# A change to a kernel

A Trainium2 kernel in raw Bass. Each change is traced through the code before it is run; then its result is given, and at the end why.

## The inputs

From the reference program:

~~~python
D_MODEL = 1024
BATCH = 1
SEQ = 2048
DEPTH = 2
CHUNK = 64
N_A_LAYERS = DEPTH // 2
N_B_LAYERS = DEPTH - N_A_LAYERS
RET_HEADS = 4
RET_QK_DIM = D_MODEL // RET_HEADS
RET_V_DIM = 2 * RET_QK_DIM
RET_WIDTH = RET_HEADS * RET_V_DIM
SWA_HEADS = 16
SWA_KV_HEADS = 2
SWA_GROUP = SWA_HEADS // SWA_KV_HEADS
SWA_HEAD_DIM = 64
SWA_WIDTH = SWA_HEADS * SWA_HEAD_DIM
WINDOW = 128
WINDOW_CHUNKS = WINDOW // CHUNK
ROPE_THETA = 10000.0
EPS = 1e-6
NEG_INF = -1e30
kernel_name = "yoco_retention_swa_sink_hybrid"
_drawn_inputs = setup_inputs
def setup_inputs(seed: int = 0) -> dict:
    key = jax.random.key(seed)
    ks = jax.random.split(key, 12)
    f32 = jnp.float32
    x = jax.random.normal(ks[0], (BATCH, SEQ, D_MODEL), f32)
    ret_norm = 1.0 + 0.02 * jax.random.normal(ks[1], (N_A_LAYERS, D_MODEL), f32)
    ret_w_in = jax.random.normal(ks[2], (N_A_LAYERS, D_MODEL, 2 * D_MODEL + 2 * RET_WIDTH), f32) * D_MODEL ** -0.5
    ret_w_out = jax.random.normal(ks[3], (N_A_LAYERS, RET_WIDTH, D_MODEL), f32) * RET_WIDTH ** -0.5
    kv_norm = 1.0 + 0.02 * jax.random.normal(ks[4], (D_MODEL,), f32)
    w_kv = jax.random.normal(ks[5], (D_MODEL, 2 * SWA_KV_HEADS * SWA_HEAD_DIM), f32) * D_MODEL ** -0.5
    swa_norm = 1.0 + 0.02 * jax.random.normal(ks[6], (N_B_LAYERS, D_MODEL), f32)
    swa_w_in = jax.random.normal(ks[7], (N_B_LAYERS, D_MODEL, 2 * SWA_WIDTH), f32) * D_MODEL ** -0.5
    swa_sinks = 2.0 + jax.random.normal(ks[8], (N_B_LAYERS, SWA_HEADS), f32)
    swa_w_out = jax.random.normal(ks[9], (N_B_LAYERS, SWA_WIDTH, D_MODEL), f32) * SWA_WIDTH ** -0.5
    final_norm = 1.0 + 0.02 * jax.random.normal(ks[10], (D_MODEL,), f32)
    return {"x": x, "ret_norm": ret_norm, "ret_w_in": ret_w_in, "ret_w_out": ret_w_out,
            "kv_norm": kv_norm, "w_kv": w_kv, "swa_norm": swa_norm, "swa_w_in": swa_w_in,
            "swa_sinks": swa_sinks, "swa_w_out": swa_w_out, "final_norm": final_norm}
def setup_inputs(seed=0):
    import zlib
    import numpy as np
    out = dict(_drawn_inputs(seed))
    spreads = {}
    factors = {'kv_norm': 8.0, 'swa_norm': 8.0, 'swa_sinks': 8.0, 'final_norm': 2.923}
    for name, (base, spread) in spreads.items():
        noise = np.random.default_rng([zlib.crc32(name.encode()), seed]).standard_normal(out[name].shape)
        drawn = base * np.exp(spread * noise) if base else spread * noise
        out[name] = __import__('jax').numpy.asarray(drawn.astype(out[name].dtype))
    for name, factor in factors.items():
        out[name] = (out[name] * factor).astype(out[name].dtype)
    return out
~~~

## The kernel

This version passes the check below. Parts that the changes do not touch are left out, as marked.

~~~python
from contextlib import ExitStack
import numpy as np
import concourse.bass as bass
from concourse import mybir
F32 = mybir.dt.float32
F32R = mybir.dt.float32r
I32 = mybir.dt.int32
ALU = mybir.AluOpType
ACT = mybir.ActivationFunctionType
AX_X = mybir.AxisListType.X
P = 128
SEQ, D = 2048, 1024
BT = 512
BLOCKS = SEQ // BT
TT = BT // P
KT = D // P
HEADS, DK, DV = 4, 256, 512
RC = 256
SH, SKV, SD = 16, 2, 64
CH = 64
NCH = BT // CH
EPS = 1e-6
X_ORDER = (4, 5, 6, 7, 0, 1, 2, 3)
NEG = -1e30
CHUNK = 2048
HEAD_CHUNKS = 8
POST_CHUNKS = 14
KV, Q0, Q1, O0 = 0, 1, 5, 10
GATE_CHUNK = [3, 3, 4, 4, 7, 7, 8, 9]
HALF_CHUNKS = (8, 9)
STEP_CHUNK = {0: 6, 3: 7, 7: 8, 10: 9, 12: 10, 15: 11}
BLOCK_CHUNKS = HEADS * HEAD_CHUNKS + POST_CHUNKS
class Count:
    def __init__(self, sem, head=0, post=0, unit=1, credit=0):
        self.sem, self.head, self.post = sem, head, post
        self.unit, self.credit = unit, credit
        self.total = HEADS * head + post
class Place:
    def __init__(self, section, b=0, h=None):
        self.section, self.b, self.h = section, b, h
    def __call__(self, c, n):
        if self.section == "start":
            return n * c.unit
        base = c.credit + n
        if self.section == "post":
            base += HEADS * c.head
        assert base > 0
        value = self.b * (c.total * c.unit) + base * c.unit
        if self.section == "head" and c.head:
            value = value + self.h * (c.head * c.unit)
        return value
def build(nc, x, x_t, stream, rope_a, rope_b, mask, ident, ret_cols, gains, sinks, fnorm, out):
    with ExitStack() as ctx:
        def sb(name, shape, dt=F32):
            return ctx.enter_context(nc.sbuf_tensor(name, shape, dt))
        def count(name, **kw):
            return Count(ctx.enter_context(nc.semaphore(name)), **kw)
        ps = ctx.enter_context(nc.psum_tensor("ps", [P, 8, 512], F32))
# ... lines 59 to 62 left out
        split_w = nc.dram_tensor("split_w", [BLOCK_CHUNKS * P, 2, CHUNK], F32, kind="Internal").ap()
# ... lines 64 to 67 left out
        kwin = sb("kwin", [P, SKV, 10, CH])
# ... lines 69 to 77 left out
        nprev = sb("nprev", [P, 1])
# ... lines 79 to 94 left out
        mx = sb("mx", [P, 4])
        mxs = sb("mxs", [P, 4])
        nm = sb("nm", [P, 2, 4])
# ... lines 98 to 116 left out
        on = ff[:, 0:2048].rearrange("p (t e) -> p t e", t=TT)
# ... lines 118 to 120 left out
        qt = ff[:, 0:4096].rearrange("p (i n f c) -> p i n f c", i=2, n=NCH, f=4)
        sgt = ff[:, 4096:8192].rearrange("p (f t) -> p f t", f=KT)
        probs = ff[:, 8192:9216].rearrange("p (a j k) -> p a j k", a=2, j=4)
# ... lines 124 to 222 left out
        qk_masked = count("qk_masked", post=2)
        mx_done = count("row_max", post=16)
# ... lines 225 to 227 left out
        e_done = count("exps", post=16)
# ... lines 229 to 244 left out
        INITS, CONSTS = 6, 4
        passed = ctx.enter_context(nc.semaphore("waits_passed"))
        block = ctx.enter_context(nc.Block())
        def chunk_view(c, kt):
            return [w[c % 2].rearrange("p (k n) -> p k n", k=kt) for w in (whi, wlo)]
        def chunk_gain(n):
            c = n - HEADS * HEAD_CHUNKS
            if c < 0 or c >= O0:
                return None
            if c == KV:
                return 1, 0, KT, CHUNK
            if c in (Q0, Q0 + 1, Q1, Q1 + 1):
                return 2, 4 * ((c - Q0) % 2), 4, CHUNK
            return 2, 0, KT, CHUNK // 2 if c in HALF_CHUNKS else CHUNK
        @block.sync
        def _(sp):
            sp.dma_start(gain[:, :, :], gains).then_inc(gain_loaded.sem, 16)
            def width(n):
                return CHUNK // 2 if n - HEADS * HEAD_CHUNKS in HALF_CHUNKS else CHUNK
            def raw_source(n):
                post = n - HEADS * HEAD_CHUNKS
                row = n - (post > HALF_CHUNKS[0])
                first = CHUNK // 2 if post == HALF_CHUNKS[1] else 0
                return stream[row * P:(row + 1) * P, first:first + width(n)]
            def store_chunk(n):
                sp.wait_ge(w_ready[n % 2].sem, 16 * (n // 2 + 1))
                sp.dma_start(split_w[n * P:(n + 1) * P, :, 0:width(n)],
                             whl[n % 2][:, :, 0:width(n)].bitcast(F32)).then_inc(w_stored[n % 2].sem, 16)
            for n in range(BLOCK_CHUNKS):
# ... lines 274 to 276 left out
                if n == 0:
                    for dst, src in ((idt[:, :], ident), (rcol[:, :], ret_cols), (tri[:, :], mask), (sink[:, :, :], sinks)):
                        sp.dma_start(dst, src).then_inc(consts.sem, 16)
                if n >= 1:
                    store_chunk(n - 1)
            store_chunk(BLOCK_CHUNKS - 1)
            for i in range(2):
                sp.wait_ge(w_stored[i].sem, 16 * (BLOCK_CHUNKS // 2))
            def load_split(at, c, src, width):
                sp.wait_ge(w_used.sem, at(w_used, c - 1))
                sp.dma_start(whl[c % 2][:, :, 0:width].bitcast(F32), src).then_inc(w_ready[c % 2].sem, 16)
            with sp.Fori(1, BLOCKS) as b:
                with sp.Fori(0, HEADS) as h:
# ... lines 290 to 297 left out
        def _(pool):
# ... lines 299 to 302 left out
            pool.memset(ones[:, :], 1.0).then_inc(inits.sem, 1)
            pool.memset(nprev[:, :], NEG).then_inc(inits.sem, 1)
            pool.wait_ge(mhalf_set.sem, 1)
            pool.wait_ge(gain_loaded.sem, 16)
            def x_root(n):
                cols = slice(4, 16) if n else slice(0, 4)
                pool.wait_ge(xms_done.sem, n + 1)
                pool.tensor_tensor(xall[:, cols], xms[:, cols], mhalf[:, cols], ALU.pow).then_inc(xrstd_done.sem, 1)
            def h_root(at, n):
                pool.wait_ge(ms_done.sem, at(ms_done, n))
                pool.tensor_tensor(rstd[:, :], ms[:, :], mhalf[:, 0:4], ALU.pow).then_inc(rstd_done.sem, 1)
# ... lines 314 to 328 left out
            def o_root(at):
                pool.wait_ge(o_var.sem, at(o_var, 1))
                pool.tensor_tensor(ors[:, :], ov2[:, :], mhalf[:, 0:4], ALU.pow).then_inc(o_rstd.sem, 1)
# ... lines 332 to 359 left out
        def _(pe):
            def three(dst, lhs, rhs, start, stop):
                pe.matmul(dst, lhs[0], rhs[0], start=start, stop=False)
                pe.matmul(dst, lhs[0], rhs[1], start=False, stop=False)
                return pe.matmul(dst, lhs[1], rhs[0], start=False, stop=stop)
            def over_tokens(t, bank, c, width, xs, first_kt, kts, start, stop):
                w = chunk_view(c, kts)
                for k in range(kts):
                    tok = slice(t * P, (t + 1) * P)
                    mm = three(ps[:, bank, 0:width], [v[:, first_kt + k, tok] for v in xs],
                               [v[:, k, 0:width] for v in w], start and k == 0, stop and k == kts - 1)
                return mm
            xs = [xhi, xlo]
            def w_wait(at, c):
                pe.wait_ge(w_ready[c % 2].sem, at(w_ready[c % 2], c // 2 + 1))
            def next_rms_row(at, bank):
                pe.wait_ge(xdiag_done.sem, at(xdiag_done, 1))
                for t in range(TT):
                    mm = pe.matmul(ps[:, bank, t * P:(t + 1) * P], rdiag[:, t, :], idt[:, :], start=True, stop=True)
                mm.then_inc(xrow_mm.sem, 1)
            def one_block(b, first, last):
# ... lines 381 to 428 left out
                    def update(c, times=1):
                        for d in range(2):
                            for k in range(2):
                                t = 2 * c + k
                                mm = three(ps[:, 2 * c + d, :], [v[:, t, d * P:(d + 1) * P] for v in kthl],
                                           [v[:, t, :] for v in vhl], k == 0, k == 1)
                            if first and c == 0 and d == 0:
                                mm.then_inc(o_cross.sem, 1)
                        mm.then_inc(u_mm.sem, times)
                    def cross(t):
                        for d in range(2):
                            mm = three(ps[:, 4 + t, :], [v[:, d, t * P:(t + 1) * P] for v in qhl],
                                       [v[:, d, :] for v in rhl], d == 0, False)
                        return mm
                    def inner(t, alone=False):
                        c = t // 2
                        for k in range(t % 2 + 1):
                            mm = three(ps[:, 4 + t, :], [v[:, c, k, (t % 2) * P:(t % 2 + 1) * P] for v in shl],
                                       [v[:, 2 * c + k, :] for v in vhl], alone and k == 0, k == t % 2)
                        mm.then_inc(o_mm.sem, 1)
# ... lines 449 to 465 left out
                    def transpose_y(t):
                        pe.wait_ge(y_done.sem, at(y_done, t + 1))
                        for e in range(4):
                            tr = pe.transpose(ps[:, 4 + t, e * P:(e + 1) * P], on[:, t, e * P:(e + 1) * P], idt[:, :])
                        tr.then_inc(yt_mm.sem, 1)
# ... lines 471 to 493 left out
                if first:
                    one_head(0, True)
                with pe.Fori(1 if first else 0, HEADS) as h:
                    one_head(h)
# ... lines 498 to 507 left out
                for k in range(KT):
                    if k in (0, 4, 5, 6, 7):
                        pe.wait_ge(x_lo.sem, at(x_lo, max(k + 1, 4)))
                    for t in range(TT):
                        mm = three(ps[:, t, 0:256], [v[:, k, t * P:(t + 1) * P] for v in xs],
# ... lines 513 to 515 left out
                def query_tile(i, half, t):
                    mm = over_tokens(t, (4 if i == 0 else 0) + t, Q0 + half, BT, xs, 4 * half, 4, half == 0, half == 1)
                    if half == 1 and t < 3:
                        mm.then_inc(q2_mm.sem, 1)
                    elif t == 3:
                        mm.then_inc(w_used.sem, 1)
                def transpose_q(i, t):
                    pe.wait_ge(q2_rot.sem, at(q2_rot, 2 * (4 * i + t + 1)))
                    for f in range(4):
                        tr = pe.transpose(ps[:, (4 if i == 0 else 0) + t, f * P:(f + 1) * P],
                                          qrot[:, f * P:(f + 1) * P], idt[:, :])
                    tr.then_inc(q2_tr.sem, 1)
# ... lines 528 to 536 left out
                for t in range(TT):
                    mm = pe.matmul(ps[:, 1, t * P:(t + 1) * P], rdiag[:, t, :], idt[:, :], start=True, stop=True)
                mm.then_inc(rrow_mm.sem, 1)
                w_wait(at, Q0 + 2 - 1)
# ... lines 541 to 547 left out
                def gate_half(f, half):
                    c = GATE_CHUNK[f]
                    if half == 0 and GATE_CHUNK[f - 1] != c:
                        w_wait(at, c)
                    width = CHUNK // 2 if c in HALF_CHUNKS else CHUNK
                    w = [v[c % 2][:, 0:width].rearrange("p (k n) -> p k n", k=KT) for v in (whi, wlo)]
                    col = 0 if c in HALF_CHUNKS else (f % 2) * P
                    for k in range(4 * half, 4 * half + 4):
                        mm = three(ps[:, f % 4, :], [v[:, k, col:col + P] for v in w],
                                   [v[:, k, :] for v in xs], k == 0, k == KT - 1)
                    if half == 1:
                        mm.then_inc(g2_mm.sem if f in (0, 2, 4) else w_used.sem, 1)
                for f in range(4):
                    if f == 0:
                        pe.wait_ge(k_win.sem, at(k_win, 4))
                    if f == 1:
                        pe.wait_ge(rrow_done.sem, at(rrow_done, 1))
                    gate_half(f, 0)
                    gate_half(f, 1)
                    if f == 0:
                        transpose_q(0, 3)
                def scores(s):
                    i, n = divmod(s, NCH)
                    if n == 0:
                        pe.wait_ge(q2_out.sem, at(q2_out, 4 * (i + 1)))
                    if s >= 2:
                        pe.wait_ge(e_done.sem, at(e_done, s - 1))
                    step = 6 if n % 2 else 5
                    for r in range(2):
                        mm = pe.matmul(ps[:, 4 + s % 2, r * 256:(r + 1) * 256],
                                       qt[:, i, n, 2 * r:2 * r + 2, :].rearrange("p f c -> p (f c)"),
                                       kwin[:, :, n // 2:n // 2 + step + 1:step, :], start=True, stop=True)
                    mm.then_inc(qk.sem, 1)
                def transpose_p(s):
                    pe.wait_ge(p_done.sem, at(p_done, s + 1))
                    if s >= 1:
                        pe.wait_ge(pt_lo.sem, at(pt_lo, s))
                    for j in range(4):
                        tr = pe.transpose(ps[:, 6, j * P:(j + 1) * P], probs[:, s % 2, j, :], idt[:, :])
                    tr.then_inc(p_tr.sem, 1)
                def values(s):
                    n = s % NCH
                    pe.wait_ge(pt_lo.sem, at(pt_lo, s + 1))
                    if s >= 1:
                        pe.wait_ge(y2.sem, at(y2, 2 * s))
                    if s == 0:
                        pe.wait_ge(v_win.sem, at(v_win, 2))
                    three(ps[:, 7, :], [vwin[:, w, n % 2, n // 2, :] for w in range(2)],
                          [v[:, s % 2, :] for v in pthl], True, True).then_inc(pv.sem, 1)
                def window_out(n, half, t):
                    w = chunk_view(2 * half + n, 4)
                    for k in range(4):
                        mm = three(ps[:, 4 * n + t, :], [v[:, 4 * half + k, t * P:(t + 1) * P] for v in y2hl],
                                   [v[:, k, :] for v in w], half == 0 and k == 0, half == 1 and k == 3)
                    if t == 3:
                        mm.then_inc(w_used.sem, 1)
                    elif half == 1:
                        mm.then_inc(o2_mm.sem, 1)
                def filler(s):
                    if s == 0:
                        w_wait(at, Q1)
                    if s < 2:
                        pe.wait_ge(g2_scaled.sem, at(g2_scaled, 2 * s + 2))
                        query_tile(1, 0, 2 * s)
                        query_tile(1, 0, 2 * s + 1)
                    elif s < 6:
                        if s == 2:
                            w_wait(at, Q1 + 2 - 1)
                        query_tile(1, 1, s - 2)
                    elif s < 14:
                        f, half = divmod(s - 6 + 8, 2)
                        if half == 0:
                            pe.wait_ge(q2_out.sem, at(q2_out, f + 1))
                        gate_half(f, half)
                    else:
                        if s == 14:
                            w_wait(at, O0)
                            pe.wait_ge(y2_lo.sem, at(y2_lo, 4))
                        pe.wait_ge(g2_scaled.sem, at(g2_scaled, s - 14 + 5))
                        window_out(0, 0, s - 14)
                for s in range(16 + 2):
                    if s < 16:
                        scores(s)
                    if 4 <= s < 8:
                        transpose_q(1, s - 4)
                    if s >= 16:
                        filler(s)
                    if s >= 2:
                        values(s - 2)
                    if 1 <= s < 17:
                        transpose_p(s - 1)
                    if s < 16:
                        filler(s)
                w_wait(at, O0 + 2 - 1)
                pe.wait_ge(e_done.sem, at(e_done, 16))
                for t in range(TT):
                    if t == 2:
                        pe.wait_ge(pt_lo.sem, at(pt_lo, 16))
                    if t == 3:
                        pe.wait_ge(y2.sem, at(y2, 32))
                    window_out(1, 0, t)
                pe.wait_ge(y2_lo.sem, at(y2_lo, 8))
                for n in range(2):
                    w_wait(at, O0 + 3 + n - 1)
                    for t in range(TT):
                        window_out(n, 1, t)
                        if n == 0 and t == 3 and not last:
                            pe.wait_ge(h2_add.sem, at(h2_add, 1))
                            next_rms_row(at, 0)
            one_block(0, True, False)
            with pe.Fori(1, BLOCKS - 1) as b:
                one_block(b, False, False)
            one_block(BLOCKS - 1, False, True)
        @block.scalar
        def _(act):
            def square_sums(at, final):
                for t in range(TT):
                    if final:
                        act.wait_ge(h2_add.sem, at(h2_add, 5 + t))
                    act.activation(squares[:, t, :], hres[:, t, :], ACT.Square, accum_out=ssq[:, t:t + 1]).then_inc(sq_sum.sem, 1)
            def load_xt(i, blk):
                act.dma_start(xt[:, 4 * i:4 * i + 4, :],
                              x_t[bass.ds(blk * P, P), i * 4 * BT:(i + 1) * 4 * BT].rearrange("p (k t) -> p k t", k=4)
                              ).then_inc(xt_loaded[i].sem, 16)
            def load_ropes(blk):
                act.dma_start(cosa[:, :, :], rope_a[bass.ds(blk * P, P), :].rearrange("p (a t) -> p a t", a=2)).then_inc(ropes_loaded.sem, 16)
                act.dma_start(cosb[:, :, :], rope_b[bass.ds(blk * P, P), :].rearrange("p (a t) -> p a t", a=2)).then_inc(ropes_loaded.sem, 16)
            def load_x(blk):
                act.dma_start(hres[:, :, :], x[bass.ds(blk * BT, BT), :].rearrange("(t p) d -> p t d", p=P)).then_inc(x_loaded.sem, 16)
            def next_hi(at, half):
                act.wait_ge(xt_loaded[half].sem, at(xt_loaded[half], 1))
                for k in range(4 * half, 4 * half + 4):
                    act.activation(xhi[:, k, :], xt[:, k, :], ACT.Copy, scale=gain[:, 0, k:k + 1]).then_inc(x_hi.sem, 1)
            def load_rows(blk):
                act.dma_start(xtok, x[blk * BT:(blk + 1) * BT, :].rearrange("(t p) d -> p t d", p=P)).then_inc(xtok_loaded.sem, 16)
            def row_squares(blk):
                act.wait_ge(xtok_loaded.sem, 16 * blk)
                for t in range(TT):
                    ins = act.activation(xtok[:, t, :], xtok[:, t, :], ACT.Square, accum_out=xssq[:, 4 * blk + t:4 * blk + t + 1])
                ins.then_inc(xsq_sum.sem, 1)
# ... lines 688 to 700 left out
            def store_out(blk):
                for t in range(TT):
                    act.wait_ge(fin.sem, Place("post", blk)(fin, t + 1))
                    act.dma_start(out[bass.ds(blk * BT + t * P, P), :], hres[:, t, :]).then_inc(out_stored.sem, 16)
            def one_block(b, first, last):
                def one_head(h, seam=False):
                    at = Place("head", b, h)
                    col = lambda n: rcol[:, bass.ds(h * 16 + n, 1)]
                    st = state[:, bass.ds(h * (2 * DV), 2 * DV)]
                    act.wait_ge(o_mm.sem, at(o_mm, 0))
# ... lines 711 to 749 left out
                    def yt_to_hi(t):
                        act.wait_ge(yt_mm.sem, at(yt_mm, t + 1))
                        act.activation(ythl[0][:, :, t * P:(t + 1) * P], ps[:, 4 + t, :].rearrange("p (e c) -> p e c", e=4),
                                       ACT.Copy).then_inc(yt_hi.sem, 1)
                    act.wait_ge(o_bias.sem, at(o_bias, 1))
                    for t in range(TT):
                        act.activation(on[:, t, :], ps[:, 4 + t, :], ACT.Identity, scale=oscale[:, t:t + 1],
                                       bias=obias[:, t:t + 1]).then_inc(o_norm.sem, 1)
                    for t in range(TT):
                        if t < 3:
# ... lines 760 to 769 left out
                else:
                    one_head(0, True)
                    with act.Fori(1, HEADS) as h:
                        one_head(h)
# ... lines 774 to 777 left out
                square_sums(at, False)
                act.activation(kwin[:, :, 5, :], kwin[:, :, 9, :], ACT.Copy).then_inc(k_carry.sem, 1)
                act.wait_ge(k_parts.sem, at(k_parts, 2))
                act.wait_ge(v_carry.sem, at(v_carry, 1))
# ... lines 782 to 784 left out
                act.wait_ge(k_carry.sem, at(k_carry, 1))
                for g in range(SKV):
                    rows = slice(g * SD, (g + 1) * SD)
                    for odd in range(2):
                        act.activation(kwin[rows, g, 6 * odd:6 * odd + 4, :],
                                       ps[rows, 0, :].rearrange("p (t o c) -> p t o c", t=TT, o=2)[:, :, odd, :],
                                       ACT.Copy).then_inc(k_win.sem, 1)
                act.wait_ge(rrow_mm.sem, at(rrow_mm, 1))
                act.activation(rrow, ps[:, 1, :], ACT.Copy).then_inc(rrow_done.sem, 1)
                def store_q(i, t):
                    act.wait_ge(q2_tr.sem, at(q2_tr, 4 * i + t + 1))
                    act.activation(qt[:, i, 2 * t:2 * t + 2, :, :],
                                   ps[:, (4 if i == 0 else 0) + t, :].rearrange("p (f n c) -> p n f c", f=4, n=2),
                                   ACT.Copy, scale=SD ** -0.5).then_inc(q2_out.sem, 1)
                def gate_silu(f):
                    act.wait_ge(g2_scaled.sem, at(g2_scaled, f + 1))
                    act.activation(sgt[:, f, :], sgt[:, f, :], ACT.Silu).then_inc(g2_silu.sem, 1)
                for t in range(TT):
                    store_q(0, t)
                for f in range(4):
                    gate_silu(f)
                def split_y(f):
                    act.activation(y2hl[0][:, f, :], sgt[:, f, :], ACT.Copy).then_inc(y2_hi.sem, 1)
                for s in range(18):
                    if s < 16:
                        act.wait_ge(nm_done.sem, at(nm_done, s + 1))
                        if s >= 2:
                            act.wait_ge(p_tr.sem, at(p_tr, s - 1))
                        for j in range(4):
                            act.activation(probs[:, s % 2, j, :], ps[:, 4 + s % 2, j * P:(j + 1) * P], ACT.Exp, bias=nm[:, s % 2, j:j + 1],
                                           accum_out=esum[:, s % 2, j:j + 1])
                        act.wait_ge(sd_done.sem, at(sd_done, s + 1))
                        act.activation(esk[:, s % 2, :], sd[:, s % 2, :], ACT.Exp).then_inc(e_done.sem, 1)
                    if 4 <= s < 8:
                        store_q(1, s - 4)
                    if s >= 1 and s < 17:
                        act.wait_ge(p_tr.sem, at(p_tr, s))
                        if s >= 3:
                            act.wait_ge(pv.sem, at(pv, s - 2))
                        act.activation(pthl[0][:, (s - 1) % 2, :], ps[:, 6, :], ACT.Copy).then_inc(pt_hi.sem, 1)
                    if s == 16:
                        for f in range(4, 8):
                            gate_silu(f)
                    if s in (10, 11):
                        if s == 10:
                            act.wait_ge(y2.sem, at(y2, 16))
                        split_y(2 * (s - 10))
                        split_y(2 * (s - 10) + 1)
                    if s == 16:
                        if not last:
                            act.wait_ge(qk.sem, at(qk, 16))
                            load_xt(1, b + 1)
                            act.wait_ge(g2_scaled.sem, at(g2_scaled, 8))
                            load_ropes(b + 1)
# ... lines 839 to 843 left out
                if not last:
                    load_xt(0, b + 1)
                    next_hi(at, 1)
                    next_hi(at, 0)
                square_sums(at, True)
                if last:
                    store_out(b)
            one_block(0, True, False)
            with act.Fori(1, BLOCKS - 1) as b:
                one_block(b, False, False)
            one_block(BLOCKS - 1, False, True)
            act.wait_ge(out_stored.sem, 16 * (1 + 4 * BLOCKS))
        @block.vector
        def _(dve):
            def less_hi(dst, src, hi, c):
                return dve.tensor_tensor(dst, src, hi.bitcast(F32), ALU.subtract).then_inc(c.sem, 1)
            def scaled_less_hi(dst, src, scale, hi, c):
                return dve.scalar_tensor_tensor(dst, src, scale, hi.bitcast(F32), ALU.mult, ALU.subtract).then_inc(c.sem, 1)
            def mean_square(at, n, squares):
                dve.wait_ge(sq_sum.sem, at(sq_sum, squares))
                dve.tensor_scalar(ms[:, :], ssq[:, :], 1.0 / D, EPS, ALU.mult, ALU.add).then_inc(ms_done.sem, 1)
            def spread(root, c):
                dve.tensor_tensor(rdiag, ones[:, :].unsqueeze(1).broadcast_to([P, TT, P]),
                                  root[:, :].unsqueeze(2).broadcast_to([P, TT, P]), ALU.mult).then_inc(c.sem, 1)
            def next_root(at, blk):
                dve.tensor_copy(xrstd[:, :], xall[:, bass.ds(blk * 4, 4)]).then_inc(vcol_step.sem, 1)
                dve.wait_ge(vcol_step.sem, at(vcol_step, 1))
                dve.tensor_tensor(vcol[:, :, :], rcol[:, :].rearrange("p (h c) -> p h c", h=HEADS)[:, :, 0:4],
                                  xrstd[:, :].unsqueeze(1).broadcast_to([P, HEADS, 4]), ALU.mult).then_inc(vcol_done.sem, 1)
                spread(xrstd, xdiag_done)
            def scale_ropes(at, bank):
                dve.wait_ge(ropes_loaded.sem, at(ropes_loaded, 2))
                dve.wait_ge(xrow_mm.sem, at(xrow_mm, 1))
                dve.tensor_tensor(cosa[:, :, :], cosa[:, :, :], ps[:, bank:bank + 1, :].broadcast_to([P, 2, BT]),
                                  ALU.mult).then_inc(ropes_scaled.sem, 1)
            def next_lo(at, first, n):
                k = X_ORDER[n]
                dve.wait_ge(x_hi.sem, at(x_hi, first + n + 1))
                scaled_less_hi(xlo[:, k, :], xt[:, k, :], gain[:, 0, k:k + 1], xhi[:, k, :], x_lo)
            def split_chunk(n):
                dve.wait_ge(w_hi.sem, n + 1)
                if chunk_gain(n) is None:
                    ins = dve.tensor_tensor(wlo[n % 2], raw[n % 2][:, :], whi[n % 2].bitcast(F32), ALU.subtract)
                else:
                    norm, first_kt, kts, width = chunk_gain(n)
                    lo, hi, src = [v[:, 0:width].rearrange("p (k n) -> p k n", k=kts) for v in (wlo[n % 2], whi[n % 2], raw[n % 2])]
                    for k in range(kts):
                        ins = dve.scalar_tensor_tensor(lo[:, k, :], src[:, k, :], gain[:, norm, first_kt + k:first_kt + k + 1],
                                                       hi[:, k, :].bitcast(F32), ALU.mult, ALU.subtract)
                ins.then_inc(w_ready[n % 2].sem, 16)
            dve.memset(state[:, :], 0.0).then_inc(inits.sem, 1)
            dve.memset(kwin[:, :, :, :], 0.0).then_inc(inits.sem, 1)
            at = Place("start")
            split_chunk(0)
            for n in range(KT):
                next_lo(at, 0, n)
            dve.wait_ge(xsq_sum.sem, 1)
            dve.tensor_scalar(xms[:, 0:4], xssq[:, 0:4], 1.0 / D, EPS, ALU.mult, ALU.add).then_inc(xms_done.sem, 1)
            split_chunk(1)
            dve.wait_ge(consts.sem, 16 * CONSTS)
# ... lines 904 to 907 left out
            def norm_tile(blk, t, roots):
                dve.wait_ge(rstd_done.sem, Place("post", blk)(rstd_done, roots))
                dve.scalar_tensor_tensor(hres[:, t, :], hres[:, t, :], rstd[:, t:t + 1], fn[:, :],
                                         ALU.mult, ALU.mult).then_inc(fin.sem, 1)
            def final_norm(blk):
                dve.wait_ge(fn_loaded.sem, Place("post", blk)(fn_loaded, 1))
                for t in range(TT):
                    norm_tile(blk, t, 2)
            def one_block(b, first, last):
                def one_head(h, seam=False):
                    at = Place("head", b, h)
                    n0 = h * HEAD_CHUNKS if first else None
                    if first and h > 0:
                        split_chunk(n0 + 1)
                    col = lambda n, m=1: rcol[:, bass.ds(h * 16 + n, m)]
                    st = state[:, bass.ds(h * (2 * DV), 2 * DV)]
                    r_flat = [r.rearrange("p d e -> p (d e)") for r in rhl]
                    def rope(n, dst):
                        both = [P, 2, BT]
                        dve.tensor_tensor(rot, ps[:, 2 * n:2 * n + 2, :], cosa[:, 0:1, :].broadcast_to(both), ALU.mult).then_inc(rope_mul.sem, 1)
                        dve.tensor_tensor(sinp, ps[:, 2 * n:2 * n + 2, :], cosa[:, 1:2, :].broadcast_to(both), ALU.mult).then_inc(rope_mul.sem, 1)
                        dve.wait_ge(rope_mul.sem, at(rope_mul, 2 * n + 2))
                        dve.tensor_tensor(dst[:, 0, :], rot[:, 0, :], sinp[:, 1, :], ALU.subtract).then_inc(rope_rot.sem, 1)
                        dve.tensor_tensor(dst[:, 1, :], rot[:, 1, :], sinp[:, 0, :], ALU.add).then_inc(rope_rot.sem, 1)
                    dve.wait_ge(ropes_scaled.sem, at(ropes_scaled, 0))
                    dve.wait_ge(w_used.sem, at(w_used, 1))
# ... lines 934 to 967 left out
                    def state_update(c, times=1):
                        dve.wait_ge(u_mm.sem, at(u_mm, c + 1))
                        dve.wait_ge(r_lo.sem, at(r_lo, c + 1))
                        dve.scalar_tensor_tensor(st, st, col(12), ps[:, 2 * c:2 * c + 2, :].rearrange("p d e -> p (d e)"),
                                                 ALU.mult, ALU.add).then_inc(a_new.sem, times)
                    def statistics(t):
                        dve.wait_ge(o_mm.sem, at(o_mm, t + 1))
                        dve.bn_stats(bst[:, t, :], ps[:, 4 + t, :]).then_inc(o_stat.sem, 1)
                        dve.wait_ge(o_stat.sem, at(o_stat, t + 1))
                        dve.sem_inc(passed, 1)
                        dve.bn_aggr(mv[:, t, :], bst[:, t, :]).then_inc(o_mv.sem, 1)
# ... lines 979 to 992 left out
                    dve.wait_ge(o_var1.sem, at(o_var1, 1))
                    dve.tensor_scalar(ov2[:, :], ov[:, :], EPS, None, ALU.add).then_inc(o_var.sem, 1)
                    dve.wait_ge(o_rstd.sem, at(o_rstd, 1))
                    dve.tensor_tensor(oscale[:, :], ors[:, :], col(8, 4), ALU.mult).then_inc(o_scale.sem, 1)
                    dve.wait_ge(o_scale.sem, at(o_scale, 1))
                    dve.scalar_tensor_tensor(obias[:, :], mv[:, :, 0], -1.0, oscale[:, :], ALU.mult, ALU.mult).then_inc(o_bias.sem, 1)
                    def gate_y(t):
                        dve.wait_ge(o_norm.sem, at(o_norm, t + 1))
                        dve.wait_ge(g_silu.sem, at(g_silu, t + 1))
                        dve.tensor_tensor(on[:, t, :], on[:, t, :], sg[:, t, :], ALU.mult).then_inc(y_done.sem, 1)
                    def split_yt(t):
                        dve.wait_ge(yt_hi.sem, at(yt_hi, t + 1))
                        less_hi(ythl[1][:, :, t * P:(t + 1) * P], ps[:, 4 + t, :].rearrange("p (e c) -> p e c", e=4),
                                ythl[0][:, :, t * P:(t + 1) * P], yt_lo)
                    def add_to_h(n, t):
                        if t < 3:
                            dve.wait_ge(out_mm.sem, at(out_mm, 3 * n + t + 1))
                        else:
                            dve.wait_ge(w_used.sem, at(w_used, 7 + n))
                        cols = hres[:, t, n * 512:(n + 1) * 512]
                        dve.tensor_tensor(cols, cols, ps[:, 4 * n + t, :], ALU.add).then_inc(h_add.sem, 1)
                    if first:
                        split_chunk(n0 + 6)
                    if first and h == 3:
                        dve.wait_ge(xsq_sum.sem, 4)
                        dve.tensor_scalar(xms[:, 4:16], xssq[:, 4:16], 1.0 / D, EPS, ALU.mult, ALU.add).then_inc(xms_done.sem, 1)
                    dve.wait_ge(x_loaded.sem, at(x_loaded, 0))
                    gate_y(0)
# ... lines 1021 to 1040 left out
                else:
                    one_head(0, True)
                    with dve.Fori(1, HEADS) as h:
                        one_head(h)
                n0 = HEADS * HEAD_CHUNKS
                at = Place("post", b)
                dve.tensor_copy(vwin[SD:P, :, 0, 0, :], vwin[SD:P, :, 1, 3, :].bitcast(F32)).then_inc(v_carry.sem, 1)
                for k in range(KT):
                    dve.wait_ge(x_hi.sem, at(x_hi, k + 1))
# ... lines 1050 to 1065 left out
                dve.wait_ge(k_parts.sem, at(k_parts, 2))
                halves = lambda v, g: v.rearrange("p (g a c) -> p g a c", g=g, a=2)
                r, q = halves(qrot, 8), halves(qsin, 8)
                dve.tensor_tensor(r[:, :, 0, :], r[:, :, 0, :], q[:, :, 1, :], ALU.subtract).then_inc(k_rot.sem, 1)
                dve.tensor_tensor(r[:, :, 1, :], r[:, :, 1, :], q[:, :, 0, :], ALU.add).then_inc(k_rot.sem, 1)
                for t in range(TT):
                    dve.wait_ge(v2_hi.sem, at(v2_hi, t + 1))
# ... lines 1073 to 1075 left out
                dve.wait_ge(v2_lo.sem, at(v2_lo, 4))
                dve.tensor_copy(vwin[0:SD, :, 0], vwin[0:SD, :, 1].bitcast(F32)).then_inc(v_win.sem, 1)
                dve.tensor_copy(vwin[SD:P, :, 0, 1:4, :], vwin[SD:P, :, 1, 0:3, :].bitcast(F32)).then_inc(v_win.sem, 1)
                def rope_q(i, t):
                    m = 4 * i + t
# ... lines 1081 to 1090 left out
                    else:
                        dve.wait_ge(q2_rot.sem, at(q2_rot, 2 * m))
                    src = ps[:, (4 if i == 0 else 0) + t, :].rearrange("p (g c) -> p g c", c=32)
                    r, q = qrot, qsin
                    for dst, a in ((r, 0), (q, 1)):
                        dve.tensor_tensor(dst.rearrange("p (g c) -> p g c", c=32), src,
                                          cosb[:, a, t * 32:(t + 1) * 32].unsqueeze(1).broadcast_to([P, 16, 32]),
                                          ALU.mult).then_inc(q2_parts.sem, 1)
                    dve.wait_ge(q2_parts.sem, at(q2_parts, 2 * m + 2))
                    r, q = halves(r, 8), halves(q, 8)
                    dve.tensor_tensor(r[:, :, 0, :], r[:, :, 0, :], q[:, :, 1, :], ALU.subtract).then_inc(q2_rot.sem, 1)
                    dve.tensor_tensor(r[:, :, 1, :], r[:, :, 1, :], q[:, :, 0, :], ALU.add).then_inc(q2_rot.sem, 1)
                def scale_gate(f):
                    if f in (0, 2, 4):
                        dve.wait_ge(g2_mm.sem, at(g2_mm, f // 2 + 1))
                    else:
                        dve.wait_ge(w_used.sem, at(w_used, GATE_CHUNK[f] + 1))
                    dve.tensor_tensor(sgt[:, f, :], ps[:, f % 4, :], rrow, ALU.mult).then_inc(g2_scaled.sem, 1)
                for t in range(TT):
                    if first and t == 1:
                        split_chunk(n0 + 3)
                    rope_q(0, t)
                dve.wait_ge(rrow_done.sem, at(rrow_done, 1))
                if first:
                    split_chunk(n0 + 4)
                for f in range(4):
                    if first and f == 2:
                        split_chunk(n0 + Q1)
                    scale_gate(f)
                def row_max(s):
                    i, n = divmod(s, NCH)
                    src = ps[:, 4 + s % 2, :].rearrange("p (j k) -> p j k", j=4)
                    dve.wait_ge(qk.sem, at(qk, s + 1))
                    if n == 0:
                        dve.wait_ge(nprev_set.sem, at(nprev_set, 0))
                        dve.tensor_scalar(src[:, :, CH:2 * CH], src[:, :, CH:2 * CH], nprev[:, 0:1], None, ALU.add).then_inc(qk_masked.sem, 1)
                        dve.wait_ge(qk_masked.sem, at(qk_masked, i + 1))
                    if s >= 1:
                        dve.wait_ge(mxs_done.sem, at(mxs_done, s))
                        dve.wait_ge(sd_done.sem, at(sd_done, s))
                    dve.tensor_reduce(mx[:, :], src, AX_X, ALU.max).then_inc(mx_done.sem, 1)
                    dve.wait_ge(mx_done.sem, at(mx_done, s + 1))
                    dve.tensor_tensor(mxs[:, :], mx[:, :], sink[:, i, :], ALU.max).then_inc(mxs_done.sem, 1)
                    dve.wait_ge(mxs_done.sem, at(mxs_done, s + 1))
                    dve.tensor_scalar(nm[:, s % 2, :], mxs[:, :], -1.0, None, ALU.mult).then_inc(nm_done.sem, 1)
                    dve.tensor_tensor(sd[:, s % 2, :], sink[:, i, :], mxs[:, :], ALU.subtract).then_inc(sd_done.sem, 1)
                def probabilities(s):
                    dve.wait_ge(e_done.sem, at(e_done, s + 1))
                    if s >= 1:
                        dve.wait_ge(p_done.sem, at(p_done, s))
                    dve.tensor_tensor(den[:, :], esum[:, s % 2, :], esk[:, s % 2, :], ALU.add).then_inc(den_done.sem, 1)
                    dve.wait_ge(den_done.sem, at(den_done, s + 1))
                    dve.reciprocal(rinv[:, :], den[:, :]).then_inc(rinv_done.sem, 1)
                    dve.wait_ge(rinv_done.sem, at(rinv_done, s + 1))
                    dve.tensor_tensor(probs[:, s % 2], probs[:, s % 2], rinv[:, :].unsqueeze(2).broadcast_to([P, 4, P]), ALU.mult).then_inc(p_done.sem, 1)
                def split_pt(s):
                    dve.wait_ge(pt_hi.sem, at(pt_hi, s + 1))
                    less_hi(pthl[1][:, s % 2, :], ps[:, 6, :], pthl[0][:, s % 2, :], pt_lo)
                def gate(s):
                    i, n = divmod(s, NCH)
                    dve.wait_ge(pv.sem, at(pv, s + 1))
                    for g in range(SKV):
                        rows = slice(g * SD, (g + 1) * SD)
                        o = ps[rows, 7, :].rearrange("p (r g f c) -> p r g f c", r=2, g=2, f=2)[:, :, g]
                        to = (sgt if i == 0 else held)[rows, 0:4, n * CH:(n + 1) * CH].rearrange("p (r f) c -> p r f c", r=2)
                        if i == 0:
                            dve.tensor_tensor(to, o, to, ALU.mult).then_inc(y2.sem, 1)
                        else:
                            dve.tensor_copy(to, o).then_inc(y2.sem, 1)
                def split_y(f):
                    dve.wait_ge(y2_hi.sem, at(y2_hi, f + 1))
                    less_hi(y2hl[1][:, f, :], sgt[:, f, :], y2hl[0][:, f, :], y2_lo)
                for s in range(18):
# ... lines 1164 to 1182 left out
                    if first and s in STEP_CHUNK:
                        split_chunk(n0 + STEP_CHUNK[s])
                dve.memset(nprev[:, :], 0.0).then_inc(nprev_set.sem, 1)
                dve.wait_ge(y2.sem, at(y2, 32))
                dve.wait_ge(g2_silu.sem, at(g2_silu, 8))
# ... lines 1188 to 1200 left out
                def add_to_h2(n, t):
                    if t < 3:
                        dve.wait_ge(o2_mm.sem, at(o2_mm, 3 * n + t + 1))
                    else:
                        dve.wait_ge(w_used.sem, at(w_used, O0 + 3 + n))
                    cols = hres[:, t, n * 512:(n + 1) * 512]
                    dve.tensor_tensor(cols, cols, ps[:, 4 * n + t, :], ALU.add).then_inc(h2_add.sem, 1)
                for t in range(TT):
                    add_to_h2(0, t)
# ... lines 1210 to 1216 left out
                else:
                    def mean_square_of(t):
                        dve.wait_ge(sq_sum.sem, at(sq_sum, 5 + t))
                        dve.tensor_scalar(ms[:, t:t + 1], ssq[:, t:t + 1], 1.0 / D, EPS, ALU.mult, ALU.add).then_inc(ms_done.sem, 1)
                    add_to_h2(1, 0)
                    add_to_h2(1, 1)
# ... lines 1223 to 1232 left out
                    norm_tile(b, 3, 5)
            one_block(0, True, False)
            with dve.Fori(1, BLOCKS - 1) as b:
                one_block(b, False, False)
            one_block(BLOCKS - 1, False, True)
def tables():
    def rope(dim):
        inv = (1.0 / (np.float32(10000.0) ** (np.arange(0, dim, 2, dtype=np.float32) / np.float32(dim)))).astype(np.float32)
        ang = (np.arange(SEQ, dtype=np.float32)[:, None] * inv[None, :]).astype(np.float32)
        return np.cos(ang), np.sin(ang)
# ... lines 1243 to 1272 left out
    rows = inputs["swa_w_out"][0].reshape(SKV, SH // SKV, SD, D).transpose(1, 0, 2, 3).reshape(D, D)
# ... lines 1274 to 1289 left out
def kernel(**inputs):
    import concourse.bacc as bacc
    from concourse.bass_utils import run_bass_kernel_spmd as run
    nc = bacc.Bacc("TRN2", target_bir_lowering=False, num_devices=1, dynamic_dma_scratch_size=1024)
    given = {k: np.asarray(v) for k, v in inputs.items()}
    arrays = {k: np.ascontiguousarray(v) for k, v in lay_out(given).items()}
    arrays.update({k: np.ascontiguousarray(v, dtype=np.float32) for k, v in tables().items()})
    aps = {k: nc.dram_tensor(f"in_{k}", list(v.shape), F32, kind="ExternalInput").ap() for k, v in arrays.items()}
    res = nc.dram_tensor("out_0", [SEQ, D], F32, kind="ExternalOutput").ap()
    build(nc, out=res, **aps)
    r = run(nc, [{f"in_{k}": v for k, v in arrays.items()}], core_ids=[0])
    return r.results[0]["out_0"].reshape(1, SEQ, D)
~~~

## The check

Each version is built for the chip and then run in the instruction-level simulator with its race detector on. The run must end, and the outputs must be finite and agree with the reference within bounds. A version can fail by a data race, a semaphore race, a deadlock, NaN or inf, wrong values, a read of memory that it has not written, or a refusal by the build. The simulator fills memory that was never written with NaN and refuses most reads of bytes that still belong to an earlier tile.

## Change 1, to the kernel above

~~~diff
--- before.py
+++ after.py
@@ -574,9 +574,11 @@
                         pe.wait_ge(e_done.sem, at(e_done, s - 1))
                     step = 6 if n % 2 else 5
                     for r in range(2):
-                        mm = pe.matmul(ps[:, 4 + s % 2, r * 256:(r + 1) * 256],
-                                       qt[:, i, n, 2 * r:2 * r + 2, :].rearrange("p f c -> p (f c)"),
-                                       kwin[:, :, n // 2:n // 2 + step + 1:step, :], start=True, stop=True)
+                        for g in range(SKV):
+                            rows = slice(g * SD, (g + 1) * SD)
+                            mm = pe.matmul(ps[:, 4 + s % 2, r * 256 + g * P:r * 256 + (g + 1) * P],
+                                           qt[rows, i, n, 2 * r:2 * r + 2, :].rearrange("p f c -> p (f c)"),
+                                           kwin[rows, g, n // 2:n // 2 + step + 1:step, :], start=True, stop=True)
                     mm.then_inc(qk.sem, 1)
                 def transpose_p(s):
                     pe.wait_ge(p_done.sem, at(p_done, s + 1))
~~~

### Trace

1. The single hunk, in `scores(s)` on PE, replaces each of the two score matmuls (128 contraction rows, 256 columns) with two matmuls of 64 rows and 128 columns. It touches `qt[rows, ...]`, `kwin[rows, g, ...]`, PSUM banks `4 + s % 2`, and the instruction that carries `qk`.

2. Columns and values. The old moving operand `kwin[:, :, n // 2:n // 2 + step + 1:step, :]` has free dims (g=2, chunk=2, 64), so its column is `g*128 + chunk*64 + c`, offset by `r*256`. The new output starts at `r*256 + g*128` and is 128 wide, which is the same place. Does the 64-row contraction give the same sum? `kwin` is zeroed by `dve.memset(kwin[:, :, :, :], 0.0)`. It is written by `act.activation(kwin[rows, g, 6 * odd:6 * odd + 4, :], ...)`, only on rows `g*64:(g+1)*64` of plane g. The carry `kwin[:, :, 5, :] <- kwin[:, :, 9, :]` copies zeros in the other rows. The rows that were dropped therefore contributed zeros, and the sums agree.

3. Indices by hand. s=0 has n=0, step 5, slice `0:6:5`, chunks 0 and 5, bank 4. s=1 has n=1, step 6, slice `0:7:6`, chunks 0 and 6, bank 5. s=8 has i=1, n=0, bank 4. s=15 has n=7, step 6, slice `3:10:6`, chunks 3 and 9, within the 10 chunks. The bytes read are a subset of those read before, so nothing unwritten is newly read.

4. Operand legality. `qt[rows, ...]` gives a stationary operand of 64 partitions by 128 elements, and `kwin[rows, g, ...]` gives a moving operand of 64 partitions by 128 elements. Both start at partition 0 for g=0 and at partition 64 for g=1. The Trainium skill, "TensorE: Matmul & The Clock Gate", says the row tile position follows the operands' start partition, at 0/32/64/96. Both starts are allowed values and the two operands match. The output covers partitions 0–127 from partition 0, and all dtypes are fp32.

5. Written-bits. Each of the four matmuls has `start=True, stop=True`, so each clears the bits of the whole bank and overwrites its own 128 columns. The data in the other columns stays, and none of the four accumulates onto another. The masked add in `row_max` is a DVE write and does not depend on the bits. No value is lost this way.

6. Semaphores. `mm.then_inc(qk.sem, 1)` still fires once per s, on the last matmul (r=1, g=1), which makes 16 per block. `row_max` waits for `at(qk, s + 1)` and ACT waits for `at(qk, 16)`, and both counts are still met. The TensorE page cited in step 4 states that matmuls start and end in program order, so the last increment covers the first three for readers. The waits on `q2_out` and `e_done` ahead of the loop are unchanged, and they still keep ACT and DVE out of the bank.

7. Neighbours on PE. At s=0 the sequence into bank 4 is as follows:
   - (r0, g0): row tile at 0, columns 0:128
   - (r0, g1): row tile at 64, columns 128:256
   - (r1, g0): row tile at 0, columns 256:384
   - (r1, g1): row tile at 64, columns 384:512

   All four write quadrants 0–3 of the same bank. Can a tile-0 write and a tile-64 write be in flight together? Matmuls on distinct row groups run concurrently, starting a few ns apart. In-order start and end does not stop them from overlapping. The Trainium skill, "PSUM — Partial Sum Buffer", states that different row tiles may not access one PSUM bank at the same time and that software must synchronise them. It records a collision error for two such writes into one bank and quadrant at four or more fp32 columns, and each matmul here writes 128.

8. Is there a line that separates them? The inner `for g in range(SKV)` body holds only the matmul. There is no `then_inc` on the g=0 matmul and no `pe.wait_ge` before the g=1 matmul. The waits `q2_out` and `e_done` come before the whole group. Disjoint columns do not close the suspicion, because the bank and quadrant are the unit of conflict. The old code used full 128-row matmuls, so no two row tiles shared a bank.

9. Parts of `one_block` and `lay_out` are left out. The finding rests only on the printed loop.

10. Weighing. Values, indices, written-bits and semaphore counts close. The pair (r0, g0) and (r0, g1) writes bank 4 from different row tiles with nothing between them, first at s=0 of block 0 and again at every s. This is a PSUM bank conflict between two TensorE writes, present in the program on every schedule. The forecast is a failure by data race there. A refusal at build for the same pair and a pass are the less likely outcomes.

Verdict before the run: it fails with a data race (chance of passing: 22 in 100).

### Result

The version failed with a data race.

~~~text
PsumBankConflict: PSUM bank conflict (core 0): PE WRITE(ps) and the earlier PE WRITE(ps) both use PSUM bank 4, partitions 0-31, and nothing orders them: the earlier instruction is PE instruction #2293 and engine PE is only synchronized with PE instructions through #2220. PSUM collision: two Tensor Engine matmuls from different row tiles (stationary operands at SBUF partitions 0 and 64, tiling mode 64x128) write the same PSUM bank quadrant (partitions 0-127 and 0-127) without ordering. The PE array runs different row tiles of one tiling mode concurrently; on trn2 this is NRT error 1004 (PSUM_COLLISION) at 4 or more fp32 columns per matmul and silently wrong sums at 1-2 columns.
Prior Instruction I-2215 :  PE Matmult wait:S[q_stored]>=4 out=[dt.float32@ps_set+2048:[[4096, 128], [1, 128]]] in=[dt.float32@kwin_set:[[1280, 64], [320, 2], [1, 64]], dt.float32@ff_set:[[10240, 64], [1, 128]]] start_tensor_calc=True stop_tensor_calc=True tile_size=(64, 128) tile_position=(0, 0) 
Current Instruction I-2216 :  PE Matmult out=[dt.float32@ps_set+2176:[[4096, 128], [1, 128]]] in=[dt.float32@kwin_set+82560:[[1280, 64], [320, 2], [1, 64]], dt.float32@ff_set+655360:[[10240, 64], [1, 128]]] start_tensor_calc=True stop_tensor_calc=True tile_size=(64, 128) tile_position=(64, 0) 
~~~

## Trying a fix

Steps 7 and 8 found it: I-2215 at tile (0, 0) and I-2216 at (64, 0) are s=0's (r0, g0) and (r0, g1), both in bank 4, unordered. Grouping by `g` leaves one tile change per bank; PE must wait there for the g=0 pair's completion.

~~~diff
--- before.py
+++ after.py
@@ -222,4 +222,5 @@
         qk = count("qk", post=16)
         qk_masked = count("qk_masked", post=2)
+        qk_low = count("qk_low", post=16)
         mx_done = count("row_max", post=16)
         mxs_done = count("row_max_sink", post=16)
@@ -574,7 +575,10 @@
                         pe.wait_ge(e_done.sem, at(e_done, s - 1))
                     step = 6 if n % 2 else 5
-                    for r in range(2):
-                        for g in range(SKV):
-                            rows = slice(g * SD, (g + 1) * SD)
+                    for g in range(SKV):
+                        rows = slice(g * SD, (g + 1) * SD)
+                        if g == 1:
+                            mm.then_inc(qk_low.sem, 1)
+                            pe.wait_ge(qk_low.sem, at(qk_low, s + 1))
+                        for r in range(2):
                             mm = pe.matmul(ps[:, 4 + s % 2, r * 256 + g * P:r * 256 + (g + 1) * P],
                                            qt[rows, i, n, 2 * r:2 * r + 2, :].rearrange("p f c -> p (f c)"),
~~~

Both g=0 matmuls finish before either g=1 matmul starts. The next scores use the other bank, and the return at s+2 waits on `e_done`, which follows `qk`. `qk_low` gains 16 per block, matching `post=16`, and each later increment follows the previous wait. `qk` still fires once per step, on the last matmul. One more semaphore and an unseen use of these banks are the small remaining risks. Chance of passing: 90 in 100.

The patched version passed the check.

The run confirms that the wait on `qk_low` closes the reported pair, that its count fits, and that the values hold; the patched version was not run on a chip. The patch cures the fault. It keeps the 64-row split and gives up the overlap of the two row tiles within a step.

## Why change 1 failed

The deciding rule is in the Trainium skill, "PSUM — Partial Sum Buffer": different row tiles may not access one bank at once, and software must order them. The original kernel was safe because each score matmul used all 128 rows, so all of them ran on one row tile.

A chip would be harmed too: that page records error 1004 at four or more fp32 columns, and these matmuls write 128.

The trace in hindsight. Steps 7 and 8 decided it and hold. The message also confirms step 4's fp32 operands, `ff` included, whose declaration is not printed, and step 3's chunk step of 5 (stride 320 = 5×64). The doubt about a refusal at build is settled: the kernel built and ran. Step 2's claim that the other `kwin` rows hold zeros rested on left-out lines not writing them. The patched version keeps the 64-row operands and output columns and passed, which bears out steps 2 and 5 on values within the check's bounds. Step 10 is loose where it says that the pair writes bank 4 "again at every s": the bank is `4 + s % 2`, so the pair at odd s writes bank 5. The later pairs were not shown separately, since the message names only the first. The patched version showed no second fault.

To carry over. When a 128-row matmul is split into matmuls whose operands start at different partitions, check that no two row tiles of one tiling mode write the same PSUM bank and quadrant without a wait or an explicit drain between them. Disjoint columns and PE program order do not separate them.
